# A change to a kernel

A Trainium2 kernel in Tile for eight cores. Each change is traced through the code before it is run; then its result is given, and at the end why.

## The inputs

From the reference program:

~~~python
D_MODEL = 1024
BATCH = 1
SEQ = 256
DEPTH = 1
D_CONV = D_MODEL
CONV_W = 3
N_HEADS = 8
HEAD_DIM = 128
D_ATTN = N_HEADS * HEAD_DIM
MOBA_BLOCK = 256
MOBA_TOPK = 3
Q_CHUNK = 64
D_FF = 2816
EPS = 1e-6
D_IN = 3 * D_CONV + 3 * D_ATTN + 2 * D_MODEL
kernel_name = "hybrid_conv_moba_gated_block"
_drawn_inputs = setup_float32
def setup_float32(seed: int = 0) -> dict:
    key = jax.random.key(0)
    ks = jax.random.split(key, 16)
    nrm = lambda k, shape, fan_in: jax.random.normal(k, shape, jnp.float32) * (fan_in ** -0.5)
    return {
        "x": jax.random.normal(ks[0], (BATCH, SEQ, D_MODEL), jnp.float32),
        "norm_mix": 1.0 + 0.02 * jax.random.normal(ks[1], (D_MODEL,), jnp.float32),
        "w_in": nrm(ks[2], (D_MODEL, D_IN), D_MODEL),
        "conv_a_w": nrm(ks[3], (CONV_W, D_CONV), CONV_W),
        "q_norm": 1.0 + 0.02 * jax.random.normal(ks[4], (HEAD_DIM,), jnp.float32),
        "k_norm": 1.0 + 0.02 * jax.random.normal(ks[5], (HEAD_DIM,), jnp.float32),
        "w_out_a": nrm(ks[6], (D_CONV, D_MODEL), D_CONV),
        "w_out_b": nrm(ks[7], (D_ATTN, D_MODEL), D_ATTN),
        "w_o": nrm(ks[8], (D_MODEL, D_MODEL), D_MODEL),
        "norm_ffn": 1.0 + 0.02 * jax.random.normal(ks[9], (D_MODEL,), jnp.float32),
        "w_up": nrm(ks[10], (D_MODEL, 2 * D_FF), D_MODEL),
        "ffn_conv_w": nrm(ks[11], (CONV_W, 2 * D_FF), CONV_W),
        "ffn_conv_b": 0.02 * jax.random.normal(ks[12], (2 * D_FF,), jnp.float32),
        "w_down": nrm(ks[13], (D_FF, D_MODEL), D_FF),
    }
def setup_float32(seed=0):
    import zlib
    import numpy as np
    out = dict(_drawn_inputs(seed))
    spreads = {}
    factors = {'norm_mix': 2.795,
     'q_norm': 8.0,
     'k_norm': 21.909,
     'norm_ffn': 12.246,
     'ffn_conv_b': 12.455}
    for name, (base, spread) in spreads.items():
        noise = np.random.default_rng([zlib.crc32(name.encode()), seed]).standard_normal(out[name].shape)
        drawn = base * np.exp(spread * noise) if base else spread * noise
        out[name] = __import__('jax').numpy.asarray(drawn.astype(out[name].dtype))
    for name, factor in factors.items():
        out[name] = (out[name] * factor).astype(out[name].dtype)
    return out
def setup_inputs():
    return {k: jnp.asarray(v).astype(jnp.bfloat16) for k, v in setup_float32(0).items()}
~~~

## The kernel

This version passes the check below. Parts that the changes do not touch are left out, as marked.

~~~python
import concourse.bass as bass
from concourse import mybir
from concourse.libnrt import PhysicalAddress, get_dma_mask_from_physical
BF = mybir.dt.bfloat16
F32 = mybir.dt.float32
ACT = mybir.ActivationFunctionType
ALU = mybir.AluOpType
AX = mybir.AxisListType
ET = mybir.EngineType
ALL = ("core_a", "core_b", "hbm")
GROUPS = [list(range(8))]
FT = [(0, 128), (128, 128), (256, 96)]
EPS = 1e-6
def J(r):
    return (r % 2) * 4 + r // 2
def input_shard_spec():
    half = ("hbm", "core_a", "core_b")
    return {
# ... lines 19 to 23 left out
        "w_out_a": (None, ALL),
        "w_out_b": (None, ALL),
        "w_o": (None, half),
        "w_down": (ALL, None),
    }
def kernel(tc, ins, outs):
    nc = tc.nc
    out = outs[0]
    pe, dve, act, pool, sp = nc.tensor, nc.vector, nc.scalar, nc.gpsimd, nc.sync
    with tc.sbuf_pool(name="w", bufs=1) as W, tc.sbuf_pool(name="a", bufs=1) as A, tc.psum_pool(
        name="ps", bufs=1
    ) as PS, tc.manual_schedule(engines={ET.PE, ET.SP, ET.Activation, ET.DVE, ET.Pool}):
        big = lambda nm, shape=(128, 512): PS.tile(list(shape), F32, name=nm, tag="big", bufs=6)
        xn = A.tile([128, 2, 512], BF, name="x_nat")
        for t in range(2):
            act.dma_start(out=xn[:, t], in_=ins["x"][0, t * 128 : (t + 1) * 128, :])
        grow = A.tile([4, 128], BF, name="grow")
        pool.dma_start(out=grow[:], in_=ins["norm_mix"].rearrange("(t p) -> t p", p=128))
        frow = A.tile([4, 2, 352], BF, name="frow")
        xcol = A.tile([128, 2, 128], BF, name="xcol")
        prow = A.tile([6, 128], BF, name="prow")
        pid = sp.partition_id()
        def load(dst, src, after=None):
            i = sp.dma_start(out=dst, in_=src)
            if after is not None:
                tc.add_manual_dep(
                    i.ins, after.ins.name,
                    mybir.DependencyInfo(mybir.DependencyClass.Sync, mybir.DependencyReason.DATA),
                    reason="leave the queues to the exchange before this load",
                )
            return i
        wseg = {}
        wout = {}
        pair = (pid // 2) * 256
        SEG = {"bg": 0, "cg": 1, "xa": 2, "q": 3, "k": 4, "v": 5, "ga": 6, "gb": 7}
        def load_seg(nm, after=None):
            wseg[nm] = W.tile([128, 4, 256], BF, name="w_" + nm)
            return load(
                wseg[nm][:],
                ins["w_in"][:, bass.ds(pair + SEG[nm] * 1024, 256)].rearrange("(t p) f -> p t f", p=128),
                after,
            )
        def load_out(nm, kk, after=None):
            if kk == 0:
                wout[nm] = W.tile([128, 8, 128], BF, name=nm)
            load(
                wout[nm][:, kk * 4 : kk * 4 + 4],
                ins[nm][kk * 512 : kk * 512 + 512, :].rearrange("(t p) f -> p t f", p=128),
                after,
            )
        wup = W.tile([128, 8, 2, 352], BF, name="wup")
        wdn = W.tile([128, 3, 1024], BF, name="wdn")
        def load_up(piece, after):
            a, g = piece // 2, piece % 2
            load(
                wup[:, a * 2 : a * 2 + 2, g, :],
                ins["w_up"][a * 256 : a * 256 + 256, bass.ds(pid * 352 + g * 2816, 352)].rearrange(
                    "(t p) f -> p t f", p=128
                ),
                after,
            )
        def load_down(after):
            for i, (o, n_) in enumerate(FT):
                load(wdn[:n_, i, :], ins["w_down"][o : o + n_, :], after)
        load_seg("k")
        load_seg("q")
        load_seg("v")
        load_seg("cg")
        load_seg("xa")
        sp.dma_start(out=prow[0:3, :], in_=ins["conv_a_w"][:, :])
        sp.dma_start(out=prow[3:4, :], in_=ins["norm_ffn"].rearrange("(o p) -> o p", o=1))
        sp.dma_start(out=prow[4:5, :], in_=ins["q_norm"].rearrange("(o p) -> o p", o=1))
        sp.dma_start(out=prow[5:6, :], in_=ins["k_norm"].rearrange("(o p) -> o p", o=1))
        ones = A.tile([128, 128], BF, name="ones")
        dve.memset(ones[:], 1.0)
        zero = A.tile([128, 128], BF, name="zero")
        dve.memset(zero[:], 0.0)
        mhalf = A.tile([128, 2], F32, name="mhalf")
        dve.memset(mhalf[:], -0.5)
        onesf = A.tile([128, 128], F32, name="onesf")
        dve.memset(onesf[:], 1.0)
        tab = A.tile([128, 1], F32, name="tab")
# ... lines 106 to 111 stand in the diff
            channel_multiplier=1,
        )
        mask = A.tile([128, 128], BF, name="mask")
        pool.affine_select(
            out=mask[:], in_=zero[:], pattern=[[-1, 128]], compare_op=ALU.is_ge, fill=-1e30, base=0,
            channel_multiplier=1,
        )
        identf = A.tile([128, 128], F32, name="identf")
        pool.affine_select(
            out=identf[:], in_=onesf[:], pattern=[[-1, 128]], compare_op=ALU.is_equal, fill=0.0, base=0,
            channel_multiplier=1,
        )
        def warm(n):
            pw = PS.tile([128, 128], F32, name="pw", tag="misc")
            for _ in range(n):
                pe.matmul(pw[:], ones[:], ones[:], start=True, stop=True)
        SEGS = ("k", "q", "v", "cg", "xa", "bg", "ga", "gb")
        snd = {nm: A.tile([128, 256], BF, name="snd_" + nm) for nm in SEGS}
        rcv = {nm: A.tile([128, 256], BF, name="rcv_" + nm) for nm in SEGS}
        snd["ss"] = A.tile([128, 2], F32, name="snd_ss")
        rcv["ss"] = A.tile([128, 2], F32, name="rcv_ss")
        yaG = [A.tile([128, 8, 128], BF, name=f"yaG{t}") for t in range(2)]
        oG = [A.tile([128, 8, 128], BF, name=f"oG{t}") for t in range(2)]
        mG = [A.tile([128, 8, 128], BF, name=f"mG{t}") for t in range(2)]
        xG = [A.tile([128, 8, 128], BF, name=f"xG{t}") for t in range(2)]
        sG = [A.tile([8, 128], F32, name=f"sG{t}") for t in range(2)]
        part = [A.tile([128, 8, 128], BF, name=f"part{t}") for t in range(2)]
        slots = [A.tile([128, 8, 128], BF, name=f"slots{t}") for t in range(2)]
        shard = [A.tile([128, 128], BF, name=f"shard{t}") for t in range(2)]
        fin = [A.tile([128, 8, 128], BF, name=f"fin{t}") for t in range(2)]
        with tc.collective(
            replica_groups=GROUPS,
            shared_outs=[r_[:] for r_ in rcv.values()]
            + [t_[:] for l_ in (oG, yaG, mG, xG, sG, slots, fin) for t_ in l_],
            sems=36,
        ) as cc:
            nsem = [0]
            local = []
            def sem():
                nsem[0] += 1
                return cc.sems[nsem[0] - 1]
            def xchg(dst, src, early=False, **kw):
                s = sem()
                if early:
                    kw["local_sem"] = sem()
                    local.append((kw["local_sem"], nc.gpsimd.remote_dma_broadcast_local_sem_inc, src))
                inc = cc.remote_dma_broadcast_einops(dst, src, remote_sem=s, **kw)
                cc.wait_inc(s, inc, acquire=[dst])
            def swap(nm):
                there, here = sem(), sem()
                for arm in tc.SwitchCoreId([ET.Pool], n=128):
                    to = PhysicalAddress.from_phys(arm.pa.phys ^ 1)
                    engines = get_dma_mask_from_physical(arm.pa.phys, arm.pa.phys ^ 1)
                    cc.remote_dma_fused(
                        [
                            bass.RemoteDMATransfer(
                                dma_engine_mask=engines,
                                srcs=[snd[nm][:]],
                                dsts=[bass.Dst(rcv[nm][:], rid=to.rid, pnc=to.pnc, write_sem=there.sem)],
                                alu_op=bass.HOSTGEN_ALU_COPY,
                            )
                        ],
                        local_sem=here,
                    )
                cc.wait_inc(there, 16, acquire=[rcv[nm][:]])
                local.append((here, 16, snd[nm][:]))
            AG = dict(repeat="R p f -> S p R f")
            warm(24)
            pgc = PS.tile([128, 4], BF, name="pgc", tag="misc")
            xT = A.tile([128, 4, 256], BF, name="xT")
            sq = A.tile([128, 512], BF, name="sq")
            gmix = A.tile([128, 4], F32, name="gmix")
            pe.transpose(pgc[:], grow[:, :], ident[:4, :4])
            dve.tensor_copy(gmix[:], pgc[:])
            ssv = snd["ss"]
            for t in range(2):
                act.activation(sq[:], xn[:, t], ACT.Square, accum_out=ssv[:, t : t + 1])
            for t in range(2):
                rows = slice(t * 128, (t + 1) * 128)
                for c in range(2):
                    pt = PS.tile([128, 2, 128], BF, name="pt", tag="big", bufs=6)
                    for k in range(2):
                        pe.transpose(pt[:, k, :], xn[:, t, (c * 2 + k) * 128 : (c * 2 + k + 1) * 128], ident[:])
                    if c == 0:
                        dve.tensor_tensor(
                            xT[:, 0:2, rows], pt[:], gmix[:, 0:2].unsqueeze(2).to_broadcast([128, 2, 128]), ALU.mult
                        )
                    else:
# ... lines 200 to 298 stand in the diff
            load(
# ... lines 300 to 391 stand in the diff
            yaT = A.tile([128, 256], BF, name="yaT")
            for t in range(2):
# ... lines 394 to 424 stand in the diff
                    for j in range(3):
                        if g:
                            act.mul(fdiag[:n_, g, i, j, :n_], ident[:n_, :n_], fcol[:n_, g, i, j : j + 1])
                        else:
# ... lines 429 to 455 stand in the diff
            srow = A.tile([1, 256], F32, name="srow")
            pus = [[None] * 3, [None] * 3]
            for t in range(2):
                rows = slice(t * 128, (t + 1) * 128)
                px = big("px", (128, 128))
                for k in range(8):
                    pe.matmul(px[:], wout["w_o"][:, k], mG[t][:, k], start=(k == 0), stop=(k == 7))
                s_x = dve.scalar_tensor_tensor(x1g[:, rows], px[:], gh[:], xresg[:, rows], ALU.mult, ALU.add)
                xchg(xG[t][:], x1g[:, rows], **AG)
                dve.scalar_tensor_tensor(x1T[:, rows], px[:], 0.5, xres[:, rows], ALU.mult, ALU.add)
                dve.tensor_mul(sqx[:, rows], x1T[:, rows], x1T[:, rows])
                psr = PS.tile([1, 128], F32, name="psr", tag="pt")
                pe.matmul(psr[:], ones[:, 0:1], sqx[:, rows], start=True, stop=True)
                s_r = act.copy(srow[:, rows], psr[:])
# ... lines 470 to 475 stand in the diff
            un = A.tile([128, 2, 3, 260], BF, name="un")
            dve.memset(un[:, :, :, 0:2], 0.0)
            h = A.tile([128, 3, 256], BF, name="h")
            ssx = A.tile([128, 2], F32, name="ssx")
            rsx = A.tile([128, 2], F32, name="rsx")
            RX = A.tile([128, 256], F32, name="RX")
            gs = A.tile([128, 2, 3, 128], F32, name="gs")
            slot = [0, 2, 4, 6, 1, 3, 5, 7]
            def up(t, i, kts):
                o, n_ = FT[i]
                if 0 in kts:
                    pus[t][i] = big("pu", (128, 2, 128))
                for kt in kts:
                    for g in range(2):
                        pe.matmul(
                            pus[t][i][:n_, g], wup[:, kt, g, o : o + n_], xG[t][:, slot[kt]],
                            start=(kt == 0 and g == 0), stop=(kt == 7 and g == 1),
                        )
            def stat_a(t):
                pst = PS.tile([128, 1], F32, name="pst", tag="misc")
                pe.matmul(pst[:], sG[t][:, :], onesf[0:8, 0:1], start=True, stop=True)
                dve.tensor_scalar(ssx[:, t : t + 1], pst[:], 1.0 / 1024, EPS, ALU.mult, ALU.add)
                pool.tensor_tensor(rsx[:, t : t + 1], ssx[:, t : t + 1], mhalf[:, 0:1], ALU.pow)
            def stat_b(t):
                RXp = PS.tile([128, 128], F32, name="RXp", tag="misc")
                pe.matmul(RXp[:], rsx[:, t : t + 1].to_broadcast([128, 128]), identf[:], start=True, stop=True)
                act.copy(RX[:, t * 128 : (t + 1) * 128], RXp[:])
            def norm(t, i):
                n_ = FT[i][1]
                dve.tensor_tensor(
                    un[:n_, :, i, 2 + t * 128 : 130 + t * 128], pus[t][i][:n_],
                    RX[:n_, t * 128 : (t + 1) * 128].unsqueeze(1).to_broadcast([n_, 2, 128]), ALU.mult,
                )
            def conv_mm(t, i):
                n_ = FT[i][1]
                pc = PS.tile([128, 2, 128], F32, name="pc", tag=("pt", "misc")[(3 * t + i) % 2])
                for g in range(2):
                    for j in range(3):
                        pe.matmul(
                            pc[:n_, g], fdiag[:n_, g, i, j, :n_], un[:n_, g, i, t * 128 + j : t * 128 + j + 128],
                            start=(j == 0), stop=(j == 2),
                        )
                act.activation(gs[:n_, t, i], pc[:n_, 0], ACT.Silu, bias=fcol[:n_, 0, i, 3:4])
                return pc
            def conv_h(t, i, pc):
                n_ = FT[i][1]
                dve.scalar_tensor_tensor(
                    h[:n_, i, t * 128 : (t + 1) * 128], pc[:n_, 1], fcol[:n_, 1, i, 3:4], gs[:n_, t, i],
                    ALU.add, ALU.mult,
                )
            def down(t, half, evac=True):
                rows = slice(t * 128, (t + 1) * 128)
                pds = [big("pd", (128, 256)) for _ in range(2)]
                for i, (o, n_) in enumerate(FT):
                    for c in range(2):
                        col = (half * 2 + c) * 256
                        pe.matmul(
                            pds[c][:], h[:n_, i, rows], wdn[:n_, i, col : col + 256],
                            start=(i == 0), stop=(i == 2),
                        )
                return pds
            def spill(t, half, pds):
                for c in range(2):
                    q = half * 2 + c
                    r = [slot[2 * q], slot[2 * q + 1]]
                    to = part[t][:, r[0] : r[1] + 1 : 2, :]
                    src = pds[c][:].rearrange("p (b f) -> p b f", b=2)
                    if c:
                        act.copy(to, src)
                    else:
                        dve.tensor_copy(to, src)
            def gather(t):
                rows = slice(t * 128, (t + 1) * 128)
                pf = PS.tile([128, 128], F32, name="pf", tag="misc")
                pe.matmul(pf[:], x1T[:, rows], ident[:], start=True, stop=False)
                for r in range(8):
                    pe.matmul(pf[:], ident[:], slots[t][:, r], start=False, stop=(r == 7))
                act.copy(shard[t][:], pf[:])
                xchg(fin[t][:], shard[t][:], **AG)
            low, high = (0, 1, 2, 3), (4, 5, 6, 7)
# ... lines 556 to 588 left out
            xchg(slots[0][:], part[0][:], rearrange="R p S f -> S p R f")
# ... lines 590 to 593 left out
            xchg(slots[1][:], part[1][:], rearrange="R p S f -> S p R f")
            gather(0)
            for here, inc, src in local:
                cc.wait_inc(here, inc, acquire_for_writing=[src], block_collective=True)
# ... lines 598 to 604 left out
~~~

## The check

Each version is built for the chip and then run in the instruction-level simulator with its race detector on. The run must end, and the outputs must be finite and agree with the reference within bounds. A version can fail by a data race, a semaphore race, a deadlock, NaN or inf, wrong values, a read of memory that it has not written, or a refusal by the build. The simulator fills memory that was never written with NaN and refuses most reads of bytes that still belong to an earlier tile. Tile gives a tile its slot at its first write; tiles of one tag take their slots in the order in which the code first writes them, while other ready work may be reordered; a deadlock over slots is found when the kernel is built.

## Change 1, to the kernel above

~~~diff
--- before.py
+++ after.py
@@ -106,6 +106,7 @@
         act.activation(tab[:], ones[:, 0:1], ACT.Exp)
         h_d = dve.partition_id() % 2
         h_a = act.partition_id() % 2
+        h_p = pe.partition_id() % 2
         ident = A.tile([128, 128], BF, name="ident")
         pool.affine_select(
             out=ident[:], in_=ones[:], pattern=[[-1, 128]], compare_op=ALU.is_equal, fill=0.0, base=0,
@@ -200,99 +201,117 @@
                         for k in range(2):
                             act.mul(xT[:, 2 + k, rows], pt[:, k], gmix[:, 2 + k : 3 + k])
             warm(2)
-            own, got = {}, {}
-            def nat_mm(nm):
-                own[nm] = p = big("p_" + nm, (128, 2, 256))
-                for t in range(2):
-                    for k in range(4):
-                        i = pe.matmul(
-                            p[:, t], xT[:, k, t * 128 : (t + 1) * 128], wseg[nm][:, k], start=(k == 0), stop=(k == 3)
-                        )
+            own = {}
+            def block(p, nm, off, ks, close):
+                i = None
+                for t in range(2 if nm in "kv" else 1):
+                    for k in ks:
+                        w = wseg[nm][:, k, bass.ds(off, 128)]
+                        if nm in "kv":
+                            a, b = xT[:, k, t * 128 : (t + 1) * 128], w
+                        else:
+                            a, b = w, xT[:, k]
+                        i = pe.matmul(p[t], a, b, start=(k == 0), stop=(close and k == 3))
                 return i
-            def trn_mm(nm, blocks=(0, 1)):
-                if 0 in blocks:
-                    own[nm] = big("p_" + nm, (128, 512))
-                for b in blocks:
-                    for k in range(4):
-                        i = pe.matmul(
-                            own[nm][:, b * 256 : (b + 1) * 256], wseg[nm][:, k, b * 128 : (b + 1) * 128], xT[:, k],
-                            start=(k == 0), stop=(k == 3),
-                        )
+            peer = {}
+            def peer_mm(nm, ks=range(4)):
+                if 0 in ks:
+                    peer[nm] = big("q_" + nm, (128, 256))
+                p = peer[nm]
+                views = [p[:, 0:128], p[:, 128:256]] if nm in "kv" else [p[:]]
+                i = block(views, nm, h_p * (-128) + 128, ks, True)
+                if 3 in ks:
+                    act.copy(snd[nm][:], p[:])
+                    swap(nm)
                 return i
-            def send(nm):
-                p = own[nm]
+            def own_mm(nm):
                 if nm in "kv":
-                    i = act.copy(
-                        snd[nm][:].rearrange("p (t f) -> p t f", t=2), p[:, :, bass.ds(h_a * (-128) + 128, 128)]
+                    tiles = [big("p_" + nm, (128, 128)) for _ in range(2)]
+                else:
+                    tiles = [big("p_" + nm, (128, 256))]
+                own[nm] = [t_[:] for t_ in tiles]
+                return block(own[nm], nm, h_p * 128, range(4), False)
+            def merge(nm):
+                n = len(own[nm])
+                for t, p in enumerate(own[nm]):
+                    pe.matmul(
+                        p, ident[:], rcv[nm][:, t * 256 // n : (t + 1) * 256 // n], start=False, stop=True
                     )
-                    own[nm] = p[:, :, bass.ds(h_d * 128, 128)]
-                    got[nm] = rcv[nm][:].rearrange("p (t f) -> p t f", t=2)
-                else:
-                    i = act.copy(snd[nm][:], p[:, bass.ds(h_a * (-256) + 256, 256)])
-                    own[nm] = p[:, bass.ds(h_d * 256, 256)]
-                    got[nm] = rcv[nm][:]
-                swap(nm)
-                return i
             swap("ss")
             mse = A.tile([128, 2], F32, name="mse")
             eps2 = A.tile([128, 2], F32, name="eps2")
+            epq = A.tile([128, 2], F32, name="epq")
             rst = A.tile([128, 2], F32, name="rst")
+            l_k = peer_mm("k")
+            load_seg("bg", l_k)
+            load_seg("ga")
+            own_mm("k")
+            peer_mm("q", (0, 1))
             dve.tensor_tensor(mse[:], ssv[:], rcv["ss"][:], ALU.add)
             dve.tensor_scalar(mse[:], mse[:], 1.0 / 1024, EPS, ALU.mult, ALU.add)
             dve.tensor_scalar(eps2[:], mse[:], EPS, None, ALU.mult)
-            m_k = nat_mm("k")
-            send("k")
-            load_seg("bg", m_k)
-            m_q = trn_mm("q")
-            send("q")
-            load_seg("ga", m_q)
-            load_seg("gb")
-            prc = PS.tile([128, 6], BF, name="prc", tag="pt")
-            nat_mm("v")
-            pe.transpose(prc[:], prow[:, :], ident[:6, :6])
-            R = A.tile([128, 256], F32, name="R")
-            kf = A.tile([128, 2, 128], F32, name="kf")
+            dve.tensor_scalar(epq[:], mse[:], 128 * EPS, None, ALU.mult)
+            merge("k")
+            l_q = peer_mm("q", (2, 3))
+            load_seg("gb", l_q)
+            for piece in range(2):
+                load_out("w_out_b", piece)
+            own_mm("q")
             msk = A.tile([128, 2], F32, name="msk")
             scr = A.tile([128, 2, 128], BF, name="scr")
-            for t in range(2):
-                dve.tensor_tensor(kf[:, t], own["k"][:, t], got["k"][:, t], ALU.add)
-            act.activation(scr[:, 0], kf[:, 0], ACT.Square, accum_out=msk[:, 0:1])
-            dve.scalar_tensor_tensor(
-                scr[:, 1], kf[:, 1], 1.0, kf[:, 1], ALU.mult, ALU.mult, accum_out=msk[:, 1:2]
-            )
+            act.activation(scr[:, 0], own["k"][0], ACT.Square, accum_out=msk[:, 0:1])
+            kf = A.tile([128, 128], F32, name="kf")
+            dve.tensor_copy(kf[:], own["k"][1])
+            dve.scalar_tensor_tensor(scr[:, 1], kf[:], 1.0, kf[:], ALU.mult, ALU.mult, accum_out=msk[:, 1:2])
             dve.scalar_tensor_tensor(msk[:], msk[:], 1.0 / 128, eps2[:], ALU.mult, ALU.add)
             rk = A.tile([128, 2], F32, name="rk")
             pool.tensor_tensor(rk[:], msk[:], mhalf[:], ALU.pow)
             pool.tensor_tensor(rst[:], mse[:], mhalf[:], ALU.pow)
-            qT = A.tile([128, 256], BF, name="qT")
-            dve.tensor_tensor(qT[:], own["q"], got["q"], ALU.add)
+            prc = PS.tile([128, 6], BF, name="prc", tag="pt")
+            pe.transpose(prc[:], prow[:, :], ident[:6, :6])
+            merge("q")
             pcl = A.tile([128, 6], F32, name="pcl")
             dve.tensor_copy(pcl[:], prc[:])
             qkg = A.tile([128, 1], F32, name="qkg")
             dve.tensor_mul(qkg[:], pcl[:, 4:5], pcl[:, 5:6])
-            kn = A.tile([128, 2, 128], BF, name="kn")
-            for t in range(2):
-                dve.tensor_scalar(kn[:, t], kf[:, t], rk[:, t : t + 1], None, ALU.mult)
-            trn_mm("cg")
+            qT = A.tile([128, 256], BF, name="qT")
+            act.copy(qT[:], own["q"][0])
             sqq = A.tile([128, 256], BF, name="sqq")
             act.activation(sqq[:], qT[:], ACT.Square)
-            send("v")
-            for piece in range(2):
-                load_out("w_out_b", piece)
+            kn = A.tile([128, 2, 128], BF, name="kn")
+            dve.tensor_scalar(kn[:, 0], own["k"][0], rk[:, 0:1], None, ALU.mult)
+            dve.tensor_scalar(kn[:, 1], kf[:], rk[:, 1:2], None, ALU.mult)
+            peer_mm("v")
+            pkT = PS.tile([128, 256], BF, name="pkT", tag="pt")
+            for t in range(2):
+                pe.transpose(pkT[:, t * 128 : (t + 1) * 128], kn[:, t], ident[:])
+            kT = A.tile([128, 256], BF, name="kT")
+            dve.tensor_scalar(kT[:], pkT[:], qkg[:], None, ALU.mult)
             pss = PS.tile([128, 2], F32, name="pss", tag="misc")
             for t in range(2):
                 pe.matmul(pss[:, t : t + 1], sqq[:, t * 128 : (t + 1) * 128], ones[:, 0:1], start=True, stop=True)
-            trn_mm("xa", (0,))
-            pkT = PS.tile([128, 256], BF, name="pkT", tag="pt")
-            for t in range(2):
-                pe.transpose(pkT[:, t * 128 : (t + 1) * 128], kn[:, t], ident[:])
             msq = A.tile([128, 2], F32, name="msq")
-            dve.scalar_tensor_tensor(msq[:], pss[:], 1.0 / 128, eps2[:], ALU.mult, ALU.add)
+            dve.tensor_tensor(msq[:], pss[:], epq[:], ALU.add)
             rq = A.tile([128, 2], F32, name="rq")
             pool.tensor_tensor(rq[:], msq[:], mhalf[:], ALU.pow)
-            kT = A.tile([128, 256], BF, name="kT")
-            dve.tensor_scalar(kT[:], pkT[:], qkg[:], None, ALU.mult)
-            send("cg")
+            Ss = [big("S", (128, 256)) for _ in range(2)]
+            for t in range(2):
+                pe.matmul(Ss[t][:, t * 128 : t * 128 + 128], ident[:], mask[:], start=True, stop=False)
+            for t in range(2):
+                kk = 128 * (t + 1)
+                S = Ss[t]
+                qs = qT[:, t * 128 : (t + 1) * 128]
+                pe.matmul(S[:, t * 128 : kk], qs, kT[:, t * 128 : kk], start=False, stop=True)
+                if t:
+                    pe.matmul(S[:, 0:128], qs, kT[:, 0:128], start=True, stop=True)
+            nmx = A.tile([128, 2], F32, name="nmx")
+            l = A.tile([128, 2], F32, name="l")
+            rl = A.tile([128, 2], F32, name="rl")
+            P = A.tile([128, 2, 256], BF, name="P")
+            PT = A.tile([128, 3, 128], BF, name="PT")
+            oT = A.tile([128, 256], BF, name="oT")
+            cdiag = A.tile([128, 3, 128], BF, name="cdiag")
+            peer_mm("cg")
             for piece in range(2):
                 load_out("w_out_a", piece)
             load(frow[0:3], ins["ffn_conv_w"].rearrange("j (g f) -> j g f", g=2)[:, :, bass.ds(pid * 352, 352)])
@@ -300,92 +319,71 @@
                 frow[3:4],
                 ins["ffn_conv_b"].rearrange("(o g f) -> o g f", o=1, g=2)[:, :, bass.ds(pid * 352, 352)],
             )
-            load_out("w_o", 0)
-            Ss = [big("S", (128, 256)) for _ in range(2)]
-            for t in range(2):
-                pe.matmul(Ss[t][:, t * 128 : t * 128 + 128], ident[:], mask[:], start=True, stop=False)
-            trn_mm("xa", (1,))
-            cdiag = A.tile([128, 3, 128], BF, name="cdiag")
-            dve.tensor_scalar(cdiag[:, 0], ident[:], pcl[:, 0:1], None, ALU.mult)
-            for j in range(1, 3):
-                act.mul(cdiag[:, j], ident[:], pcl[:, j : j + 1])
-            send("xa")
-            rqs = A.tile([128, 2], F32, name="rqs")
-            nmx = A.tile([128, 2], F32, name="nmx")
-            l = A.tile([128, 2], F32, name="l")
-            rl = A.tile([128, 2], F32, name="rl")
-            P = A.tile([128, 2, 256], BF, name="P")
-            PT = A.tile([128, 3, 128], BF, name="PT")
-            oT = A.tile([128, 256], BF, name="oT")
-            for t in range(2):
-                kk = 128 * (t + 1)
-                S = Ss[t]
-                qs = qT[:, t * 128 : (t + 1) * 128]
-                pe.matmul(S[:, t * 128 : kk], qs, kT[:, t * 128 : kk], start=False, stop=True)
-                if t:
-                    pe.matmul(S[:, 0:128], qs, kT[:, 0:128], start=True, stop=True)
-            trn_mm("bg")
-            dve.tensor_scalar(rqs[:], rq[:], 128**-0.5, None, ALU.mult)
-            for t in range(2):
-                kk = 128 * (t + 1)
-                dve.tensor_reduce(nmx[:, t : t + 1], Ss[t][:, :kk], AX.X, ALU.max, negate=True)
-                dve.tensor_mul(nmx[:, t : t + 1], nmx[:, t : t + 1], rqs[:, t : t + 1])
-                act.activation(
-                    P[:, t, :kk], Ss[t][:, :kk], ACT.Exp, bias=nmx[:, t : t + 1], scale=rqs[:, t : t + 1],
-                    accum_out=l[:, t : t + 1],
-                )
-            send("bg")
             Rp = PS.tile([128, 256], F32, name="Rp", tag="misc")
             for t in range(2):
                 pe.matmul(
                     Rp[:, t * 128 : (t + 1) * 128], rst[:, t : t + 1].to_broadcast([128, 128]), identf[:],
                     start=True, stop=True,
                 )
+            R = A.tile([128, 256], F32, name="R")
             act.copy(R[:], Rp[:])
-            vn = A.tile([128, 2, 128], BF, name="vn")
-            dve.tensor_tensor(vn[:], own["v"], got["v"], ALU.add)
-            R2 = A.tile([128, 256], F32, name="R2")
-            act.activation(R2[:], R[:], ACT.Square)
-            cgs = A.tile([128, 256], F32, name="cgs")
-            xas = A.tile([128, 256], F32, name="xas")
+            dve.tensor_scalar(cdiag[:, 0], ident[:], pcl[:, 0:1], None, ALU.mult)
+            for t in range(2):
+                kk = 128 * (t + 1)
+                dve.tensor_reduce(nmx[:, t : t + 1], Ss[t][:, :kk], AX.X, ALU.max, negate=True)
+                dve.tensor_mul(nmx[:, t : t + 1], nmx[:, t : t + 1], rq[:, t : t + 1])
+                act.activation(
+                    P[:, t, :kk], Ss[t][:, :kk], ACT.Exp, bias=nmx[:, t : t + 1], scale=rq[:, t : t + 1],
+                    accum_out=l[:, t : t + 1],
+                )
+            peer_mm("xa")
+            own_mm("v")
+            merge("v")
             pPT = [
                 PS.tile([128, 1, 128], BF, name="pPT0", tag="pt"),
-                PS.tile([128, 2, 128], BF, name="pPT1", tag="big", bufs=6),
+                PS.tile([128, 2, 128], BF, name="pPT1", tag="misc"),
             ]
-            for t in range(2):
+            vn = A.tile([128, 2, 128], BF, name="vn")
+            def weights(t):
                 kk = 128 * (t + 1)
                 dve.reciprocal(rl[:, t : t + 1], l[:, t : t + 1])
                 dve.tensor_scalar(P[:, t, :kk], P[:, t, :kk], rl[:, t : t + 1], None, ALU.mult)
                 for j in range(t + 1):
                     pe.transpose(pPT[t][:, j], P[:, t, j * 128 : (j + 1) * 128], ident[:])
-                if t == 0:
-                    trn_mm("ga", (0,))
-            dve.tensor_scalar(PT[:, 0], pPT[0][:, 0], rst[:, 0:1], None, ALU.mult)
-            dve.tensor_tensor(cgs[:], own["cg"], got["cg"], ALU.add)
-            po = [PS.tile([128, 128], F32, name=f"po{t}", tag=("pt", "misc")[t]) for t in range(2)]
+            weights(0)
+            act.mul(PT[:, 0], pPT[0][:, 0], rst[:, 0:1])
+            for t in range(2):
+                dve.tensor_copy(vn[:, t], own["v"][t])
+            peer_mm("bg")
+            weights(1)
+            po = [PS.tile([128, 128], F32, name="po0", tag="pt"), PS.tile([128, 128], F32, name="po1", tag="pt")]
             pe.matmul(po[0][:], vn[:, 0], PT[:, 0], start=True, stop=True)
+            act.copy(oT[:, 0:128], po[0][:])
+            xchg(oG[0][:], oT[:, 0:128], early=True, **AG)
             for j in range(2):
                 dve.tensor_scalar(PT[:, 1 + j], pPT[1][:, j], rst[:, j : j + 1], None, ALU.mult)
-            s_o = act.copy(oT[:, 0:128], po[0][:])
-            xchg(oG[0][:], oT[:, 0:128], early=True, **AG)
+            R2 = A.tile([128, 256], F32, name="R2")
+            peer_mm("ga")
             for j in range(2):
                 m_o = pe.matmul(po[1][:], vn[:, j], PT[:, 1 + j], start=(j == 0), stop=(j == 1))
             act.copy(oT[:, 128:256], po[1][:])
             xchg(oG[1][:], oT[:, 128:256], early=True, **AG)
-            load_out("w_o", 1, m_o)
+            act.activation(R2[:], R[:], ACT.Square)
+            load_out("w_o", 0, m_o)
             load(xcol[:], ins["x"][0, :, bass.ds((pid // 2) * 128, 128)].rearrange("(t p) f -> p t f", p=128))
-            trn_mm("ga", (1,))
-            send("ga")
-            trn_mm("gb")
-            dve.tensor_tensor(xas[:], own["xa"], got["xa"], ALU.add)
-            dve.tensor_mul(cgs[:], cgs[:], R2[:])
+            peer_mm("gb")
+            for j in range(1, 3):
+                dve.tensor_scalar(cdiag[:, j], ident[:], pcl[:, j : j + 1], None, ALU.mult)
+            cgs = A.tile([128, 256], F32, name="cgs")
+            bgs = A.tile([128, 256], F32, name="bgs")
             tcv = A.tile([128, 260], BF, name="tcv")
             dve.memset(tcv[:, 0:2], 0.0)
-            dve.tensor_tensor(tcv[:, 2:258], xas[:], cgs[:], ALU.mult)
-            s_gb = send("gb")
-            bgs = A.tile([128, 256], F32, name="bgs")
-            dve.tensor_tensor(bgs[:], own["bg"], got["bg"], ALU.add)
-            dve.tensor_mul(bgs[:], bgs[:], R[:])
+            for nm in ("cg", "xa", "bg"):
+                own_mm(nm)
+                merge(nm)
+            dve.tensor_tensor(cgs[:], own["cg"][0], R2[:], ALU.mult)
+            dve.tensor_tensor(tcv[:, 2:258], own["xa"][0], cgs[:], ALU.mult)
+            dve.tensor_tensor(bgs[:], own["bg"][0], R[:], ALU.mult)
             cvp = big("cvp", (128, 256))
             for j in range(3):
                 pe.matmul(cvp[:], cdiag[:, j], tcv[:, j : j + 256], start=(j == 0), stop=(j == 2))
@@ -394,31 +392,11 @@
                 rows = slice(t * 128, (t + 1) * 128)
                 s_ya = dve.tensor_tensor(yaT[:, rows], cvp[:, rows], bgs[:, rows], ALU.mult)
                 xchg(yaG[t][:], yaT[:, rows], early=True, **AG)
+            load_out("w_o", 1, s_ya)
             for piece in range(2):
                 load_up(piece, s_ya)
-            fcolp = PS.tile([128, 2, 3, 4], BF, name="fcolp", tag="pt")
-            for g in range(2):
-                for i, (o, n_) in enumerate(FT):
-                    pe.transpose(fcolp[:n_, g, i, :], frow[:, g, o : o + n_], ident[:4, :4])
-            fcol = A.tile([128, 2, 3, 4], F32, name="fcol")
-            act.copy(fcol[:, :, 0:2], fcolp[:, :, 0:2])
-            act.copy(fcol[:96, :, 2], fcolp[:96, :, 2])
-            th = {}
-            for nm in ("gb", "ga"):
-                gr = A.tile([128, 256], F32, name="gr_" + nm)
-                dve.tensor_tensor(gr[:], own[nm], got[nm], ALU.add)
-                dve.tensor_mul(gr[:], gr[:], R[:])
-                th[nm] = A.tile([128, 256], F32, name="th_" + nm)
-                act.activation(th[nm][:], gr[:], ACT.Tanh, scale=0.5)
-            gh = A.tile([128, 1], F32, name="gh")
-            dve.tensor_scalar(gh[:], pcl[:, 3:4], 0.5, None, ALU.mult)
-            pxr = PS.tile([128, 256], BF, name="pxr", tag="pt")
-            for t in range(2):
-                pe.transpose(pxr[:, t * 128 : (t + 1) * 128], xcol[:, t, :], ident[:])
-            xres = A.tile([128, 256], BF, name="xres")
-            act.copy(xres[:], pxr[:])
-            xresg = A.tile([128, 256], F32, name="xresg")
-            act.mul(xresg[:], pxr[:], pcl[:, 3:4])
+            own_mm("ga")
+            own_mm("gb")
             fdiag = A.tile([128, 2, 3, 3, 128], BF, name="fdiag")
             def build(g):
                 for i, (o, n_) in enumerate(FT):
@@ -429,27 +407,57 @@
                             dve.tensor_scalar(
                                 fdiag[:n_, g, i, j, :n_], ident[:n_, :n_], fcol[:n_, g, i, j : j + 1], None, ALU.mult
                             )
-            warm(16)
             ma = A.tile([128, 256], F32, name="ma")
             mT = A.tile([128, 256], BF, name="mT")
             mb = A.tile([128, 256], F32, name="mb")
             x1T = A.tile([128, 256], BF, name="x1T")
             x1g = A.tile([128, 256], BF, name="x1g")
-            def branch(w, src, dst, gate, t):
-                rows = slice(t * 128, (t + 1) * 128)
+            def product(w, src, t):
                 p = big("p" + w, (128, 128))
                 for k in range(8):
                     pe.matmul(p[:], wout[w][:, k], src[t][:, k], start=(k == 0), stop=(k == 7))
-                dve.scalar_tensor_tensor(dst[:, rows], th[gate][:, rows], 1.0, p[:], ALU.add, ALU.mult)
-            for t in range(2):
+                return p
+            def gated(p, dst, nm, t):
                 rows = slice(t * 128, (t + 1) * 128)
-                branch("w_out_b", oG, mb, "gb", t)
-                branch("w_out_a", yaG, ma, "ga", t)
+                dve.scalar_tensor_tensor(dst[:, rows], th[nm][:, rows], 1.0, p[:], ALU.add, ALU.mult)
+            th = {}
+            def gate(nm):
+                merge(nm)
+                gr = A.tile([128, 256], F32, name="gr_" + nm)
+                dve.tensor_tensor(gr[:], own[nm][0], R[:], ALU.mult)
+                th[nm] = A.tile([128, 256], F32, name="th_" + nm)
+                act.activation(th[nm][:], gr[:], ACT.Tanh, scale=0.5)
+            gh = A.tile([128, 1], F32, name="gh")
+            dve.tensor_scalar(gh[:], pcl[:, 3:4], 0.5, None, ALU.mult)
+            gate("ga")
+            pxr = PS.tile([128, 256], BF, name="pxr", tag="pt")
+            pb = [None, None]
+            for t in range(2):
+                pb[t] = product("w_out_b", oG, t)
+                if t == 0:
+                    gate("gb")
+            for t in range(2):
+                pe.transpose(pxr[:, t * 128 : (t + 1) * 128], xcol[:, t, :], ident[:])
+            xres = A.tile([128, 256], BF, name="xres")
+            act.copy(xres[:], pxr[:])
+            xresg = A.tile([128, 256], F32, name="xresg")
+            act.mul(xresg[:], pxr[:], pcl[:, 3:4])
+            for t in range(2):
+                gated(pb[t], mb, "gb", t)
+            fcolp = PS.tile([128, 2, 3, 4], BF, name="fcolp", tag="misc")
+            for t in range(2):
+                rows = slice(t * 128, (t + 1) * 128)
+                gated(product("w_out_a", yaG, t), ma, "ga", t)
                 s_m = dve.tensor_tensor(mT[:, rows], mb[:, rows], ma[:, rows], ALU.add)
                 xchg(mG[t][:], mT[:, rows], **AG)
             for piece in range(2, 4):
                 load_up(piece, s_m)
-            build(0)
+            for g in range(2):
+                for i, (o, n_) in enumerate(FT):
+                    pe.transpose(fcolp[:n_, g, i, :], frow[:, g, o : o + n_], ident[:4, :4])
+            fcol = A.tile([128, 2, 3, 4], F32, name="fcol")
+            act.copy(fcol[:, :, 0:2], fcolp[:, :, 0:2])
+            act.copy(fcol[:96, :, 2], fcolp[:96, :, 2])
             build(1)
             warm(16)
             sqx = A.tile([128, 256], BF, name="sqx")
@@ -470,6 +478,7 @@
                 xchg(sG[t][:], srow[:, rows], repeat="R p f -> S (R p) f")
                 warm(8)
             act.activation(tab[:], ones[:, 0:1], ACT.Silu)
+            build(0)
             for piece in range(4, 8):
                 load_up(piece, s_x)
             load_down(s_r)
~~~

### Trace

1. Hunks, in order.
- Hunk 1 adds `h_p = pe.partition_id() % 2`, a PE register value.
- Hunk 2 replaces `nat_mm`/`trn_mm`/`send` with `block`, `peer_mm`, `own_mm` and `merge`. It uses tag `big`, `snd`, `rcv`, sems through `swap`, new `epq`, smaller `kf`, and moved `prc`, `pkT`, `pss`, `Ss`.
- Hunk 3 moves `Rp`, softmax, `v`, `pPT1` (now `misc`), `po1` (now `pt`), the `ga`/`gb` sends and the conv gating. It drops `got`, `rqs` and `xas`.
- Hunk 4 moves `load_out("w_o", 1, ...)`, `fcolp`, gates and residual transposes.
- Hunk 5 splits `branch` into `product` and `gated`, puts `fcolp` in `misc`, and runs `build(1)` first.
- Hunk 6 runs `build(0)` after the x exchange.

2. Does the dynamic slice stay in bounds and pick the right block? `h_p` is 0 or 1. Own offset `h_p * 128` is 0 or 128; peer offset `h_p * (-128) + 128` is 128 or 0. Each ends by 256, the width of `wseg`. The old code sent block 1-h and kept block h, and the same halves result. In `nm in "kv"` only `k` and `v` match. For them `xT` is stationary [128,128] and the weights move 128 columns. For the others the weight slice is stationary and `xT[:, k]` moves 256. The slice moves only in the free dimension, so partitions stay on dim 0. Whether a register offset on a PE operand has some builder limit is not settled by any printed line; it remains a small risk.

3. Do accumulation groups clear each other? The Trainium skill's PSUM page says a `first_mm` matmul clears the bits of the whole bank over its quadrants. In `peer_mm("k")` two views share a bank. View 0 runs k=0..3 fully, then view 1 starts; view 0 is already complete and its data stays. `peer_mm("q", (0, 1))` opens a group in its own `big` bank, `merge("k")` writes two other banks, then `(2, 3)` continues q with start false. In `own_mm("k")` the halves have two separate tiles, so t=1's start does not clear t=0's bits. That matters because both stay open until `merge`, which uses `start=False`. The bits are still set, so it adds.

4. Does `merge` add the right bytes? For kv, n=2 and slices are `0:128` and `128:256`, matching `snd` views by t. For others n=1 and the slice is `0:256`. `ident` is BF, so `ident.T @ rcv` is `rcv`. `rcv` arrives through `swap`, whose `cc.wait_inc(there, 16, acquire=[rcv[nm][:]])` stands in the code before every merge of that name: k, q, v, cg, xa, bg, ga, gb each have a peer call first. The swap for q is guarded by `if 3 in ks`, so it occurs once.

5. Does the semaphore total still equal 36? Swaps: `ss` plus eight names, two each, gives 18. Early `xchg` for `oG` and `yaG`: four calls of two gives 8. `mG`, `xG`, `sG`, `slots`, `fin`: ten calls of one gives 10. The sum is 36, as declared. Each `here`/`there` is unique, so no wait can be met by another transfer's increments.

6. Does the six-slot tag `big` lock up? First writes run: four `pt`, q_k, p_k0, p_k1, q_q, p_q, q_v, S0, S1, q_cg, q_xa, p_v0, p_v1, q_bg, q_ga, q_gb, p_cg, p_xa, p_bg, cvp, p_ga, p_gb, then four products, then `px`, `pu` and `pd`.
- First trips: at q_k, the `pt` tiles are freed by the `xT` writes already issued.
- At q_v at most q_k, p_k0, p_k1, q_q, p_q and q_v are live, six.
- At S0 and S1, p_k0 needs `kn[:, 0]`, which waits on `rk` from Pool, fed by `merge("k")`; `pcl`, ahead of it on DVE, needs `prc`, transposed before `peer_mm("v")`. The p_q release is `act.copy(qT)`, after `merge("q")`. Neither needs a later PE instruction.
- At p_v1 the set is S0, S1, q_cg, q_xa, p_v0, p_v1, six. The S tiles depend only on earlier PE work.
- At p_gb the set is p_cg, p_xa, p_bg, cvp, p_ga, p_gb, six; `cvp` already needs `tcv`.
- Products: pb0 and pb1 join p_ga and p_gb, then `gated` frees them. No cycle.

7. Single-slot tags. `pt`: prc, pkT, pPT0, po0, po1, pxr, psr. `po1` shares with `po0`, but `act.copy(oT[:, 0:128], po[0][:])` precedes `po[1]`'s first matmul, and pPT0 is released by `act.mul(PT[:, 0], ...)`. `misc`: pss, Rp, pPT1, fcolp, pw. Rp goes to `R` before `weights(1)`; pPT1 goes to `PT[:, 1 + j]` before `fcolp`; `fcolp` is copied to `fcol` before `warm(16)`. `pxr` and `fcolp` are created early but take the slot at first write, so creation order does no harm. Banks are 6+1+1 = 8.

8. Can an engine's order close a cycle through Pool or SP? If swap waits sit on Pool, the order is ss, k, q, `rk`, `rst`, v, `rq`, cg. `rk` needs `merge("k")`, after the k arrival. The v send needs ACT's qT, sqq and snd copies, which need `merge("q")`, not `rq`. Each core sends in the same order. On SP, `load_out("w_o", 0, m_o)` waits for `po[1]`, whose weights were loaded earlier; `load_out("w_o", 1, s_ya)` waits for the conv product, needing no later load. `w_o` is first used after `mG`. No cycle.

9. Is the softmax scale unchanged? Before: (pss/128 + eps2)^-0.5 times 128^-0.5, that is (pss + 128·eps2)^-0.5. Now `msq = pss + epq` with `epq = mse * 128 * EPS`, and `eps2 = mse * EPS`, both after `mse` is normalised. Equal. `cgs` is (own+got)·R2, `xa` stays raw, `bgs` is times R, gates times R, and `vn` is raw with `rst` in PT: all as before.

10. Are the new operands legal? Vector instructions have at most one PSUM tensor input: `own["k"][1]` is copied to `kf` before the product with itself, `tcv` takes one PSUM and one SBUF input, and `gated` takes `th` and `p`. Pool touches only SBUF. SBUF growth is `epq`, against the removed `rqs`, `xas` and half of `kf`.

11. Are late definitions written before reading? `fcol` is written before `build(1)`; `th["gb"]` is made by `gate("gb")` at t=0, before `gated(pb[t], mb, "gb", t)`. `cdiag[:, 1]` and `[:, 2]` come before `cvp`. `build(0)` comes before the conv calls; no call to `conv_mm` is printed ahead of it, and those calls lie in left-out lines. Whether those lines use removed names such as `s_o` cannot be seen.

12. Weighing. No printed fault was found. The riskiest new access is `merge` accumulating into a group left open across other PE work. It is closed by `tiles = [big("p_" + nm, (128, 128)) for _ in range(2)]`, which gives each open group its own bank, and by the `swap` wait on `rcv`. Register offsets on PE operands leave some residual doubt. The forecast is that the version passes.

Verdict before the run: it passes the check (chance of passing: 82 in 100).

### Result

The version passed the check.

## Why change 1 passed

A near version deadlocked:

~~~text
concourse.bass_interp.DeadlockException: Deadlock detected!
Tile pPT1_1179 (needed by I-1325, InstMatmult from kernel.py::351) is waiting for a slot of tag 'misc' of pool 'ps' (bufs=1); all of that tag's slots are held by Rp_1019.
If the tiles on a line above must be live at the same time, raise bufs= for their tag or give some of them another tag.
Core 0, ins I-1326, InstMatmult from kernel.py::351 deadlocked waiting for instruction I-1325, InstMatmult from kernel.py::351 to start in instruction I-1326
Core 0, ins I-1329, InstMatmult from kernel.py::359 deadlocked waiting for instruction I-1326, InstMatmult from kernel.py::351 to start in instruction I-1329
[cut]
~~~

From that version to this one:

~~~diff
--- before.py
+++ after.py
@@ -327,4 +327,5 @@
                 )
             R = A.tile([128, 256], F32, name="R")
+            act.copy(R[:], Rp[:])
             dve.tensor_scalar(cdiag[:, 0], ident[:], pcl[:, 0:1], None, ALU.mult)
             for t in range(2):
@@ -368,5 +369,4 @@
             act.copy(oT[:, 128:256], po[1][:])
             xchg(oG[1][:], oT[:, 128:256], early=True, **AG)
-            act.copy(R[:], Rp[:])
             act.activation(R2[:], R[:], ACT.Square)
             load_out("w_o", 0, m_o)
~~~

The easiest break was the tag `misc`, which has one slot. `Rp` takes it and `pPT1` is written next. The message shows that `pPT1` gets no slot while `Rp` holds it; Tile releases `Rp` only after its last reader, `act.copy(R[:], Rp[:])`.

Here that copy, an ACT instruction, stands in the code straight after the `Rp` matmuls and ahead of `weights(1)`. Neither it nor the ACT work ahead of it needs `pPT1`, so the slot comes free for the transposes into `pPT1`.

In the near version the copy stood behind `act.copy(oT[:, 0:128], po[0][:])` and `act.copy(oT[:, 128:256], po[1][:])`, and `tc.manual_schedule` lists `ET.Activation`, so ACT's instructions keep the order of the code. The first of them needs the `po[0]` matmul, which stands on PE behind the `pPT1` transposes. Those waited for `Rp`'s slot, so the circle closed. The copy of `po[1]` adds a second circle, since its input needs `PT[:, 1 + j]`, read from `pPT1`.

The message names I-1325 waiting for `Rp_1019`, I-1326 behind I-1325, and I-1329 behind I-1326. I-1329 is likely the `po[0]` matmul; the printout is cut before the ACT side.

The two differing hunks only move this copy.

The trace in hindsight. The forecast was right. Step 7 decided it: "Rp goes to `R` before `weights(1)`" is the order whose loss deadlocked the near version, though step 12 called `merge` the riskiest access.

No step's conclusion is false here, but step 7's lists are incomplete: `pc` also uses `pt` and `misc` in turn, and `pgc`, `pst`, `RXp` and `pf` also use `misc`.

Recounted: swaps 9 × 2 = 18, early exchanges 4 × 2 = 8, other exchanges 10, total 36.

Step 5's ten includes the second `fin` exchange, whose call is not printed, so that count rested on left-out lines. Step 8's condition about waits on Pool was a guess: `cc.wait_inc` by default holds no engine.

The run settles, for build and simulator, the register offsets on PE operands from step 2 and the left-out uses of removed names from step 11. It settles nothing about the chip.

To carry over. When tiles of a one-slot PSUM tag are reordered, find the last reader of the earlier tile and check that nothing ahead of it on its in-order engine queue depends on the tile waiting for the slot.
